# A change to a kernel

A Trainium2 kernel in Tile. Each change is traced through the code before it is run; then its result is given, and at the end why.

## The inputs

From the reference program:

~~~python
D_MODEL = 2048
BATCH = 1
SEQ = 256
DEPTH = 1
N_META = 16
BLOCK_Q = 128
ATT_HEAD_DIM = 64
ATT_V_DIM = 2 * ATT_HEAD_DIM
ATT_WIDTH = D_MODEL // 2
N_ATT_HEADS = ATT_WIDTH // ATT_V_DIM
CONV_WIDTH = D_MODEL // 2
CONV_K = 3
N_BRANCH = 2
QK_WIDTH = N_ATT_HEADS * 2 * ATT_HEAD_DIM
IN_WIDTH = 3 * QK_WIDTH + 3 * CONV_WIDTH
D_FF = ((8 * D_MODEL // 3 + 255) // 256) * 256
RMS_EPS = 1e-6
NEG_INF = -1e30
kernel_name = "hybrid_diffattn_shortconv_macaron"
_drawn_inputs = setup_inputs
def setup_inputs(seed: int = 0) -> dict:
    key = jax.random.key(seed)
    ks = jax.random.split(key, 24)
    D, F = D_MODEL, D_FF
    def nrm(k, shape, scale):
        return jax.random.normal(k, shape, jnp.float32) * scale
    def gain(k, shape):
        return 1.0 + 0.02 * jax.random.normal(k, shape, jnp.float32)
    return {
        "x": nrm(ks[0], (BATCH, SEQ, D), 1.0),
        "meta_tokens": nrm(ks[1], (N_META, D), 1.0),
        "norm_ffn1": gain(ks[2], (DEPTH, D)),
        "ffn1_w_gu": nrm(ks[3], (DEPTH, D, 2 * F), D ** -0.5),
        "ffn1_w_down": nrm(ks[4], (DEPTH, F, D), F ** -0.5),
        "norm_mix": gain(ks[5], (DEPTH, D)),
        "w_in": nrm(ks[6], (DEPTH, D, IN_WIDTH), D ** -0.5),
        "conv_w": nrm(ks[7], (DEPTH, CONV_K, CONV_WIDTH), CONV_K ** -0.5),
        "lambda_q1": nrm(ks[8], (DEPTH, ATT_HEAD_DIM), 0.1),
        "lambda_k1": nrm(ks[9], (DEPTH, ATT_HEAD_DIM), 0.1),
        "lambda_q2": nrm(ks[10], (DEPTH, ATT_HEAD_DIM), 0.1),
        "lambda_k2": nrm(ks[11], (DEPTH, ATT_HEAD_DIM), 0.1),
        "subln": gain(ks[12], (DEPTH, ATT_V_DIM)),
        "w_branch": nrm(ks[13], (DEPTH, N_BRANCH, ATT_WIDTH, D), ATT_WIDTH ** -0.5),
        "w_gate": nrm(ks[14], (DEPTH, D, N_BRANCH * D), D ** -0.5),
        "w_out": nrm(ks[15], (DEPTH, D, D), D ** -0.5),
        "norm_ffn2": gain(ks[16], (DEPTH, D)),
        "ffn2_w_gu": nrm(ks[17], (DEPTH, D, 2 * F), D ** -0.5),
        "ffn2_w_down": nrm(ks[18], (DEPTH, F, D), F ** -0.5),
        "norm_final": gain(ks[19], (D,)),
    }
def setup_inputs(seed=0):
    import zlib
    import numpy as np
    out = dict(_drawn_inputs(seed))
    spreads = {}
    factors = {'norm_ffn1': 5.104,
     'norm_mix': 2.727,
     'lambda_k1': 8.0,
     'lambda_q2': 8.0,
     'subln': 8.0,
     'norm_ffn2': 8.0,
     'norm_final': 2.911}
    for name, (base, spread) in spreads.items():
        noise = np.random.default_rng([zlib.crc32(name.encode()), seed]).standard_normal(out[name].shape)
        drawn = base * np.exp(spread * noise) if base else spread * noise
        out[name] = __import__('jax').numpy.asarray(drawn.astype(out[name].dtype))
    for name, factor in factors.items():
        out[name] = (out[name] * factor).astype(out[name].dtype)
    return out
~~~

## The kernel

This version passes the check below. Parts that the changes do not touch are left out, as marked.

~~~python
import math
from contextlib import ExitStack
import concourse.bass as bass
import concourse.tile as tile
from concourse import mybir
from concourse._compat import with_exitstack
from concourse.masks import make_identity
F32 = mybir.dt.float32
F32R = mybir.dt.float32r
AF = mybir.ActivationFunctionType
ALU = mybir.AluOpType
AX = mybir.AxisListType
P = 128
D = 2048
SEQ = 256
NMETA = 16
T = SEQ + NMETA
F = 5632
DC = D // P
GC = 4
GW = GC * P
W2 = D // 2
NH = 8
HD = 64
EPS = 1e-6
NEG = -1e30
LAM_INIT = 0.8 - 0.6 * math.exp(-0.3 * 0)
KB = 2
W_BUFS = 3
ST_BUFS = 4
LB = 2
N_ACT = 24
N_AUX = 3
EVICT_AT = 1
WARM = 7
WARM_PREP = 2
HOLD = 6
LATER_AT = (4, 6)
GATES = ("DDDSDSDS", 2, {(2, 1): 3, (4, 1): 5, (6, 1): 7}, ())
FFN2_FIRST = ("DDDDSSDS", 1, {(3, 0): 4, (3, 1): 5, (6, 0): 7}, (4, 5))
FFN2 = ("DDSDSSDS", 1, {(1, 1): 2, (3, 0): 4, (3, 1): 5, (6, 0): 7}, (2, 4, 5))
AHEAD = 2
@with_exitstack
def decoder_layer(ctx: ExitStack, tc: tile.TileContext, t, out):
    nc = tc.nc
    const = ctx.enter_context(tc.tile_pool(name="const", bufs=1))
    wpool = ctx.enter_context(tc.tile_pool(name="w", bufs=W_BUFS))
    apool = ctx.enter_context(tc.tile_pool(name="a", bufs=N_ACT))
    aux = ctx.enter_context(tc.tile_pool(name="aux", bufs=N_AUX))
    tmp = ctx.enter_context(tc.tile_pool(name="tmp", bufs=2))
    psum = ctx.enter_context(tc.tile_pool(name="ps", bufs=8, space=bass.MemoryType.PSUM))
    def bank(name):
        return psum.tile([P, 512], F32, tag="acc", name=name)
    def wide(shape, name):
        return tmp.tile(shape, F32, tag="wide", bufs=4, name=name)
    ident = const.tile([P, P], F32, name="ident")
    make_identity(nc, ident)
    ones = const.tile([P, P], F32, name="ones")
    nc.vector.memset(ones, 1.0)
    warm = bank("warm")
    def keep_warm(n):
        for _ in range(n):
            nc.tensor.matmul(warm[:, :P], ones, ones, start=True, stop=True)
    keep_warm(WARM)
    grow = const.tile([DC, P], F32, name="grow")
    x = t["x"][0]
    xm = apool.tile([P, 2 * P], F32, tag="act", name="xm")
    xin = [[apool.tile([P, W2], F32, tag="act", name=f"xin{q}{i}") for i in range(2)] for q in range(2)]
    x_load = []
    def load_x(c, n):
        q, cs = c // NH, slice(c % NH * P, (c % NH + n) * P)
        for i in range(2):
            x_load[:] = [
                nc.sync.dma_start(out=xin[q][i][:, cs], in_=x[i * P : (i + 1) * P, c * P : (c + n) * P]).ins
            ]
    load_x(0, 2)
# ... lines 77 to 79 left out
    NV = 2 * DC + 3 * NH + 1
    vrows = const.tile([NV, P], F32, name="vrows")
    G_MIX, G_FFN2, G_CONV, G_SUB = 0, DC, 2 * DC, NV - 1
    lamv = const.tile([P, 4, HD], F32, name="lamv")
    def load_vectors():
        for g0, src in ((G_MIX, t["norm_mix"][0]), (G_FFN2, t["norm_ffn2"][0])):
            nc.sync.dma_start(out=vrows[g0 : g0 + DC, :], in_=src.rearrange("(c p) -> c p", p=P))
        nc.sync.dma_start(
            out=vrows[G_CONV:G_SUB, :], in_=t["conv_w"][0].rearrange("k (c p) -> (k c) p", p=P)
        )
        nc.sync.dma_start(out=vrows[G_SUB:NV, :], in_=t["subln"])
        for i, n in enumerate(("lambda_q1", "lambda_k1", "lambda_q2", "lambda_k2")):
            nc.sync.dma_start(out=lamv[:, i, :], in_=t[n][0:1, :].to_broadcast([P, HD]))
    mask = const.tile([P, T], F32, name="mask")
    nc.vector.memset(mask, 0.0)
# ... lines 95 to 105 left out
    gain1 = const.tile([P, DC], F32, name="gain1")
    nc.vector.tensor_copy(gain1, gp[:, :DC])
    vec = const.tile([P, NV], F32, name="vec")
    def col(i):
        return vec[:, i : i + 1]
    lam = const.tile([P, 1], F32, name="lam")
    subg = const.tile([P, 1], F32, name="subg")
    def make_vec():
        vp = bank("vp")
        nc.tensor.transpose(vp[:, :NV], vrows, ident[:NV, :NV])
        nc.vector.tensor_copy(vec, vp[:, :NV])
    def make_lam():
        lprod = tmp.tile([P, 2, HD], F32, tag="lprod", bufs=1, name="lprod")
        nc.vector.tensor_mul(lprod, lamv[:, 0:4:2, :], lamv[:, 1:4:2, :])
        ldot = const.tile([P, 2], F32, name="ldot")
        nc.vector.tensor_reduce(out=ldot, in_=lprod, axis=AX.X, op=ALU.add)
        lexp = const.tile([P, 2], F32, name="lexp")
        nc.scalar.activation(lexp, ldot, AF.Exp)
        nc.vector.tensor_sub(lam, lexp[:, 0:1], lexp[:, 1:2])
        nc.vector.tensor_scalar_add(lam, lam, LAM_INIT)
        nc.vector.tensor_scalar_mul(subg, col(G_SUB), 1.0 - LAM_INIT)
    sF = [apool.tile([P, GC, T], F32, tag="act", name=f"s{g}") for g in range(DC // GC)]
    def s(c, t0, t1=T):
        return sF[c // GC][:, c % GC, t0:t1]
    class Act:
        def __init__(self, name, chunks, width):
            self.width = width
            self.tiles = [
                apool.tile([P, 2, 2, width], F32R, tag="act", name=f"{name}{g}") for g in range(chunks // 2)
            ]
        def both(self, c, t0, t1):
            return self.tiles[c // 2][:, c % 2, :, t0:t1]
        def part(self, c, lo, t0, t1):
            return self.tiles[c // 2][:, c % 2, lo, t0:t1]
    def split(act, g, src):
        for k in range(2):
            tl, f = act.tiles[2 * g + k], src[:, 2 * k : 2 * k + 2, :]
            nc.scalar.copy(out=tl[:, :, 0, :], in_=f)
            nc.vector.tensor_sub(tl[:, :, 1, :], f, tl[:, :, 0, :].bitcast(F32))
    def gain_split(h, c, gain):
        w = h.width
        hi, lo = h.part(c, 0, 0, w), h.part(c, 1, 0, w)
        a = nc.scalar.mul(hi, s(c, T - w), gain)
        b = nc.vector.scalar_tensor_tensor(
            out=lo, in0=s(c, T - w), scalar=gain, in1=hi.bitcast(F32), op0=ALU.mult, op1=ALU.subtract
        )
        return a.ins, b.ins
    class Norm:
        def __init__(self, n0, name):
            self.n0, self.name, self.ssq = n0, name, None
        def add(self, c):
            first = self.ssq is None
            if first:
                self.ssq = tmp.tile([P, T], F32, tag="ssq", bufs=1, name="ssq")
            sq = self.ssq if first else tmp.tile([P, T], F32, tag="sq", name="sq")
            nc.scalar.activation(sq[:, self.n0 :], s(c, self.n0), AF.Square)
            if not first:
                self.last = nc.vector.tensor_add(self.ssq[:, self.n0 :], self.ssq[:, self.n0 :], sq[:, self.n0 :])
        def end(self):
            n0 = self.n0
            ps = bank("ssq_ps")
            nc.tensor.matmul(ps[:, n0:T], ones, self.ssq[:, n0:], start=True, stop=True)
            ms = tmp.tile([P, T], F32, tag="ms", bufs=1, name="ms")
            first = nc.vector.tensor_scalar(ms[:, n0:], ps[:, n0:T], 1.0 / D, EPS, op0=ALU.mult, op1=ALU.add)
            if n0 == 0 and self.name == "1":
                ahead_of_split[:] = [first.ins]
            self.rstd = tmp.tile([P, T], F32, tag="rstd", bufs=1, name="rstd")
            rsqrt(self.rstd[:, n0:], ms[:, n0:], [P, T - n0], self.name)
        def end_tok(self):
            ms = const.tile([P, 2], F32, name="tms" + self.name)
            for i in range(2):
                ps = bank("ssq_ps")
                nc.tensor.matmul(
                    ps[:, :1], self.ssq[:, NMETA + i * P : NMETA + (i + 1) * P], ones[:, 0:1], start=True, stop=True
                )
                nc.vector.tensor_scalar(ms[:, i : i + 1], ps[:, :1], 1.0 / D, EPS, op0=ALU.mult, op1=ALU.add)
            self.rtok = const.tile([P, 2], F32, name="rtok" + self.name)
            rsqrt(self.rtok, ms, [P, 2], "t" + self.name)
    def rsqrt(out_, ms, shape, name):
        a = tmp.tile([P, T], F32, tag="rsa", bufs=1, name="rsa" + name)[:, : shape[1]]
        nc.scalar.activation(a, ms, AF.Sqrt)
        nc.vector.reciprocal(out_, a)
        nc.vector.tensor_mul(a, out_, out_)
        nc.vector.tensor_mul(a, a, ms)
        nc.vector.tensor_scalar(a, a, -0.5, 1.5, op0=ALU.mult, op1=ALU.add)
        nc.vector.tensor_mul(out_, out_, a)
    pending = []
    last_load, ahead_of_split = [], []
    side = []
    later = []
    ahead = []
    def step(use, ring=True):
        ahead.append((use, ring))
        while sum(r for _, r in ahead) > AHEAD:
            ahead.pop(0)[0]()
    def drain():
        while ahead:
            ahead.pop(0)[0]()
    def linear(act, chunks, w, k0, c0, t0, t1, name, evict, before=None, side_at=(5, 9, 13), after=None):
# ... lines 205 to 210 left out
        acc = [bank(f"{name}_{j}") for j in range(GC)]
        ready = {}
        for b, b1 in zip(starts, starts[1:] + [len(chunks)]):
            blk = chunks[b:b1]
            r0 = (k0 + blk[0]) * P
            wh = wpool.tile([P, kb, GW], F32R, tag="wh", name="wh")
            wl = wpool.tile([P, kb, GW], F32R, tag="wl", name="wl")
            m = len(blk)
            if before is not None or b % nl == 0:
                st = wpool.tile([P, LB * kb, GW], F32, tag="st", bufs=ST_BUFS, name="st")
# ... lines 221 to 267 left out
        flush()
        pending.append(lambda: evict(acc))
    def total(ps, n):
        if 2 * n > 512:
            return ps[:, :n]
        b = tmp.tile([P, SEQ], F32, tag="half", name="half")
        nc.scalar.copy(out=b[:, :n], in_=ps[:, n : 2 * n])
        nc.vector.tensor_add(b[:, :n], ps[:, :n], b[:, :n])
        return b[:, :n]
    def flush():
        while pending:
            pending.pop(0)()
    def linear_tok(ops, chunks, k0, name, evict, side_at=(5, 9, 13), hold=0, after=None):
        (_, _, w0, c0), (_, _, w1, c1) = ops
        nk = len(chunks)
        acc, held = [], []
        def products(b, i, q, wh, wl):
            ps, act = acc[i][q], ops[q][0]
            c, first, last = chunks[b], b == 0, b == nk - 1
            t0 = ops[q][1] + i * P
            hi, lo = act.part(c, 0, t0, t0 + P), act.part(c, 1, t0, t0 + P)
            nc.tensor.matmul(ps, hi, wh[:, q, :], start=first, stop=False)
            nc.tensor.matmul(ps, lo, wh[:, q, :], start=False, stop=False)
            nc.tensor.matmul(ps, hi, wl[:, q, :], start=False, stop=last)
        def use(b, wh, wl):
            if b == 0:
                acc.extend([bank(f"{name}{i}{q}") for q in range(2)] for i in range(2))
            for i in range(2):
                if i and b >= nk - hold:
                    held.append((b, wh, wl))
                    continue
                for q in range(2):
                    products(b, i, q, wh, wl)
            if after is not None:
                after(b)
            if b == EVICT_AT:
                flush()
            if b in LATER_AT and later:
                later.pop(0)()
            if b in side_at and side:
                side.pop(0)()
            if b < nk - 1:
                return
            flush()
            if not hold:
                pending.append(lambda: evict(acc))
                return
            for q in range(2):
                evict(0, q, acc[0][q])
            for q in range(2):
                for h in held:
                    products(h[0], 1, q, h[1], h[2])
                evict(1, q, acc[1][q])
        for b, c in enumerate(chunks):
            if b % 2 == 0:
                st = wpool.tile([P, 2, 2, GW], F32, tag="st", bufs=ST_BUFS, name="st")
                r0 = (k0 + c) * P
                rows = [w[r0 : r0 + 2 * P, :].rearrange("(c p) f -> p c f", p=P) for w in (w0, w1)]
                if w1 is w0 and c1 == c0 + GW:
                    nc.sync.dma_start(out=st.rearrange("p c q f -> p c (q f)"), in_=rows[0][:, :, c0 : c0 + 2 * GW])
                else:
                    for q, cq in enumerate((c0, c1)):
                        nc.sync.dma_start(out=st[:, :, q, :], in_=rows[q][:, :, cq : cq + GW])
            wh, wl = parts(st[:, b % 2], held=b >= nk - hold)
            step(lambda b=b, wh=wh, wl=wl: use(b, wh, wl))
    part_last = []
    def parts(src, n=2, held=False):
        wh, wl = (
            tmp.tile([P, 1, GW], F32R, tag="sc", name=nm) if n == 1
            else (apool.tile([P, 2, GW], F32R, tag="act", name=nm) if held else wpool.tile([P, 2, GW], F32R, tag=nm, name=nm))
# ... lines 338 to 340 left out
        with ExitStack() as order:
            if n == 1 and part_last:
                for ins in part_last:
                    order.enter_context(tc.issue_after(ins))
            part_last[:] = [nc.scalar.copy(out=wh, in_=src).ins]
            part_last.append(nc.vector.tensor_sub(wl, src, wh.bitcast(F32)).ins)
        return wh, wl
    ng = F // GW
    halves = [list(range(0, (ng + 1) // 2)), list(range((ng + 1) // 2, ng))]
    def gate_up(h, half, w_gu, norm, n0, before=None):
        n = T - n0
        m = Act("m", len(half) * GC, n)
        for gi, g in enumerate(half):
            sg = wide([P, GC, T], "sg")
            def gate(pg, sg=sg):
                rstd = norm.rstd[:, n0:]
                for j in range(GC):
                    gt = tmp.tile([P, T], F32, tag="gt", name="gt")
                    nc.vector.tensor_mul(gt[:, :n], total(pg[j], n), rstd)
                    nc.scalar.activation(gt[:, :n], gt[:, :n], AF.Silu)
                    nc.vector.tensor_mul(sg[:, j, :n], gt[:, :n], rstd)
            def up(pu, sg=sg, gi=gi):
                for j in range(GC):
                    nc.vector.tensor_mul(sg[:, j, :n], total(pu[j], n), sg[:, j, :n])
                split(m, gi, sg[:, :, :n])
            linear(h, list(range(DC)), w_gu, 0, g * GW, 0, n, "pg", gate, before=before)
            before = None
            linear(h, list(range(DC)), w_gu, 0, F + g * GW, 0, n, "pu", up)
        return m
    class Mixed:
        def __init__(self, act, g0, in_aux):
            self.act, self.g0, self.in_aux, self.sums = act, g0, in_aux, {}
        def renorm(self, p, norm, kind):
            f = tmp.tile([P, 2, SEQ], F32, tag="sc", name="hnf")
            for k in range(2):
                c = 2 * p + k
                nc.vector.scalar_tensor_tensor(
                    out=f[:, k, :], in0=s(c, NMETA), scalar=col(self.g0 + c), in1=norm.rstd[:, NMETA:],
                    op0=ALU.mult, op1=ALU.mult,
                )
            tl = apool.tile([P, 2, 2, SEQ], F32R, tag="act", name=f"hn{p}")
            self.act.tiles.append(tl)
            nc.scalar.copy(out=tl[:, :, 0, :], in_=f)
            nc.vector.tensor_sub(tl[:, :, 1, :], f, tl[:, :, 0, :].bitcast(F32))
            if kind == "S":
                self.combine(p, f)
        def sum(self, p):
            f = tmp.tile([P, 2, SEQ], F32, tag="sc", name="sf")
            for k in range(2):
                c = 2 * p + k
                nc.vector.tensor_scalar_mul(f[:, k, :], s(c, NMETA), col(self.g0 + c))
            self.combine(p, f)
        def combine(self, p, f):
            a11, a12, a21, a22 = (f[:, c, i * P : (i + 1) * P] for i in range(2) for c in range(2))
            q = tmp.tile([P, 4, P], F32, tag="sc", name="sums")
            nc.vector.tensor_sub(q[:, 0, :], a21, a22)
            nc.vector.tensor_sub(q[:, 1, :], q[:, 0, :], a11)
            nc.vector.tensor_sub(q[:, 2, :], a11, a21)
            nc.vector.tensor_add(q[:, 3, :], a12, q[:, 1, :])
            sp = (aux if self.in_aux else apool).tile([P, 4, 2, P], F32R, tag="act", name=f"sp{p}")
            nc.scalar.copy(out=sp[:, :, 0, :], in_=q)
            nc.vector.tensor_sub(sp[:, :, 1, :], q, sp[:, :, 0, :].bitcast(F32))
            self.sums[p] = [[sp[:, k, lo, :] for lo in range(2)] for k in range(4)]
        def block(self, c, i):
            return [self.act.part(c, lo, i * P, (i + 1) * P) for lo in range(2)]
    def linear_mix(plan, a, w, cols, name, done):
        kinds, turn_at, sums_at, by_load = plan
        nd, ns = kinds.count("D"), kinds.count("S")
        left = {k: 2 * nd * (k in "234x") + ns * (k != "x") for k in "1234567x"}
        ps = {}
        def product(k, left_op, wh, wl):
            first = k not in ps
            if first:
                ps[k] = bank(name + k)
            left[k] -= 1
            hi, lo = left_op
            nc.tensor.matmul(ps[k], hi, wh, start=first, stop=False)
            nc.tensor.matmul(ps[k], lo, wh, start=False, stop=False)
            nc.tensor.matmul(ps[k], hi, wl, start=False, stop=left[k] == 0)
            if left[k] == 0:
                done(k, ps[k])
        def use(p, n, products):
            for k, left_op, wh, wl in products:
                product(k, left_op, wh, wl)
            if p == turn_at and later:
                later.pop(0)()
            if n == (1 if kinds[p] == "D" else 3):
                if p == 0:
                    flush()
                if side:
                    side.pop(0)()
        def load(p):
            st = wpool.tile([P, 2, 2, GW], F32, tag="st", bufs=ST_BUFS, name="st")
            rows = w[2 * p * P : (2 * p + 2) * P, :].rearrange("(c p) f -> p c f", p=P)
            for q in range(2):
                nc.sync.dma_start(out=st[:, :, q, :], in_=rows[:, :, cols[q] : cols[q] + GW])
            if kinds[p] == "S":
                if not by_load:
                    t13s[p] = wpool.tile([P, 2, GW], F32, tag="tt", bufs=2, name="t13")
                elif p not in by_load:
                    t13s[p] = aux.tile([P, 2, GW], F32, tag="act", name="t13")
                t24s[p] = wpool.tile([P, 2, GW], F32, tag="tt", bufs=2, name="t24")
            return st
        def sums(k):
            st, t13, t24 = loaded[k], t13s[k], t24s[k]
            if k not in by_load:
                nc.vector.tensor_add(t13, st[:, 0, :, :], st.rearrange("p c q f -> p q c f")[:, 1, :, :])
            nc.vector.tensor_add(t24[:, 0, :], t13[:, 0, :], st[:, 1, 1, :])
            nc.vector.tensor_add(t24[:, 1, :], t24[:, 0, :], st[:, 1, 0, :])
        t13s, t24s = {}, {}
        def prefetch(p):
            t13 = t13s[p] = aux.tile([P, 2, GW], F32, tag="act", name="t13")
            rows = w[2 * p * P : (2 * p + 2) * P, :].rearrange("(c p) (q f) -> p c q f", p=P, q=2)
            fs = slice(cols[0], cols[0] + GW)
            nc.gpsimd.dma_start(out=t13, in_=rows[:, 0, :, fs])
            nc.gpsimd.dma_start(out=t13, in_=rows[:, :, 1, fs], accum_op=ALU.add)
        far = 2 if by_load else 1
        loaded = {k: load(k) for k in range(far)}
        for p, kind in enumerate(kinds):
            for k in by_load:
                if k == p + 4 or (p == 0 and k < 4):
                    prefetch(k)
            st = loaded[p]
            (a11, a21), (a12, a22) = ([a.block(2 * p + c, i) for i in range(2)] for c in range(2))
            if kind == "D":
                tiles = [
                    (st[:, c], (("2", a1, 0), ("3", a1, 1), ("4", a2, 0), ("x", a2, 1)))
                    for c, (a1, a2) in enumerate(((a11, a21), (a12, a22)))
                ]
            else:
                s1, s2, s3, s4 = a.sums[p]
                tiles = [
                    (st[:, 1, 1:2, :], (("3", s4, 0),)),
                    (st[:, :, 0, :], (("1", a11, 0), ("2", a12, 1))),
                    (t24s[p], (("6", s2, 0), ("4", a22, 1))),
                    (t13s[p], (("5", s1, 0), ("7", s3, 1))),
                ]
            for n, (src, products) in enumerate(tiles):
                if n == 1 and p + far < len(kinds):
                    loaded[p + far] = load(p + far)
                wh, wl = parts(src, src.shape[1])
# ... lines 482 to 484 left out
                products = [(k, left_op, wh[:, j, :], wl[:, j, :]) for k, left_op, j in products]
                step(lambda p=p, n=n, products=products: use(p, n, products), src.shape[1] > 1)
    def mixed(plan, a, w, cols, name, end):
        ev = {}
        def done(k, ps):
            if k == "x":
                ev["u"] = wide([P, 2, GW], "u2x")
                nc.scalar.copy(out=ev["u"][:, 1, :], in_=ps)
            elif k == "3":
                ev["p3"] = ps
            elif k == "1":
                ev["e"], ev["g"] = wide([P, 2, GW], "cup"), wide([P, 2, GW], "cgate")
                nc.scalar.copy(out=ev["e"][:, 0, :], in_=ps)
            if k in "x31":
                return
            up, gt, u = ev["e"], ev["g"], ev["u"]
            if k == "2":
                nc.vector.tensor_add(gt[:, 0, :], ps, up[:, 0, :])
            elif k == "6":
                nc.vector.tensor_add(u[:, 0, :], ps, up[:, 0, :])
            elif k == "4":
                nc.vector.tensor_add(gt[:, 1, :], ps, u[:, 0, :])
            elif k == "5":
                nc.vector.tensor_sub(up[:, 0, :], ps, u[:, 0, :])
                nc.vector.tensor_add(up[:, 1, :], up[:, 0, :], u[:, 1, :])
                nc.vector.tensor_add(up[:, 0, :], ev["p3"], up[:, 0, :])
            elif k == "7":
                nc.vector.tensor_add(gt[:, 1, :], ps, gt[:, 1, :])
                nc.vector.tensor_sub(up[:, 1, :], up[:, 1, :], ps)
                pending.append(lambda: end(gt, up))
        linear_mix(plan, a, w, cols, name, done)
    def gate_up_mix(plan, a, norm, w_gu, g, m, gi):
        def end(gt, up):
            for i in range(2):
                r = norm.rtok[:, i : i + 1]
                nc.scalar.activation(gt[:, i, :], gt[:, i, :], AF.Silu, scale=r)
                nc.vector.scalar_tensor_tensor(
                    out=up[:, i, :], in0=up[:, i, :], scalar=r, in1=gt[:, i, :], op0=ALU.mult, op1=ALU.mult
                )
            for k in range(2):
                later.append(lambda k=k: back(m, 2 * gi + k, up, k))
        mixed(plan, a, w_gu, (g * GW, F + g * GW), "pg", end)
    def back(act, g, mt, k):
        pt = bank("mt_ps")
        for c in range(2):
            for i in range(2):
                nc.tensor.transpose(
                    pt[:, (2 * c + i) * P : (2 * c + i + 1) * P], mt[:, i, (2 * k + c) * P : (2 * k + c + 1) * P], ident
                )
        tl, f = act.tiles[g], pt.rearrange("p (c t) -> p c t", c=2)
        nc.scalar.copy(out=tl[:, :, 0, :], in_=f)
        nc.vector.tensor_sub(tl[:, :, 1, :], f, tl[:, :, 0, :].bitcast(F32))
# ... lines 537 to 539 left out
    def prep_meta(g):
        if not pm:
            pm.append(bank("pm"))
            for j in range(2):
                nc.tensor.transpose(pm[0][:, j * P : (j + 1) * P], xm[:, j * P : (j + 1) * P], ident)
        for j in range(2):
            cols = pm[0][:, j * P : (j + 1) * P].rearrange("p (t g) -> p g t", t=NMETA)
            nc.vector.tensor_copy(sF[g][:, j:GC:2, :NMETA], cols[:, 2 * g : 2 * g + 2, :])
    def prep(c):
        pt = bank("pt")
        q, cs = c // NH, slice(c % NH * P, (c % NH + 1) * P)
        for i in range(2):
            turned.append(nc.tensor.transpose(pt[:, i * P : (i + 1) * P], xin[q][i][:, cs], ident).ins)
        if c % GC == 0:
            prep_meta(c // GC)
        with ExitStack() as order:
            if c in (2, 3):
                order.enter_context(tc.issue_after(split_of[1]))
            v = nc.vector.tensor_copy(s(c, NMETA), pt[:, :SEQ])
        a, b = gain_split(h1, c, gain1[:, c : c + 1])
        split_of.append(b)
        return a, v.ins
    X_LOADS = {2: (2, 2), 4: (4, 4), 8: (8, 4), 10: (12, 4)}
# ... lines 563 to 584 left out
    def after1(c):
        gain_split(h2, c, col(G_MIX + c))
        norm2.add(c)
        if c == DC - 1:
            side.append(norm2.end)
    for half in halves:
# ... lines 591 to 596 left out
        for c in range(0, DC, GC):
            def down(pd, c=c, final=half is halves[-1]):
                for j in range(GC):
                    nc.vector.scalar_tensor_tensor(
                        out=s(c + j, 0), in0=pd[j][:, :T], scalar=0.5, in1=s(c + j, 0), op0=ALU.mult, op1=ALU.add
                    )
                    if final:
                        after1(c + j)
# ... lines 605 to 609 left out
    vA = apool.tile([P, NH, P], F32, tag="act", name="vA")
    nc.vector.memset(vA, 0.0)
    vN = [apool.tile([P, 2, GC, P], F32, tag="act", name=f"vN{g}") for g in range(2)]
    oN = [apool.tile([P, 2, GC, P], F32, tag="act", name=f"oN{g}") for g in range(2)]
    osq = const.tile([P, 2, NH], F32, name="osq")
    def qk_evict(dst, g, n0, nm):
        def f(ps):
            tl = apool.tile([P, GC, T - n0], F32, tag="act", name=f"{nm}T{g}")
            for j in range(GC):
                nc.vector.tensor_mul(tl[:, j, :], total(ps[j], T - n0), norm2.rstd[:, n0:])
            dst[g] = tl
        return f
# ... lines 622 to 627 left out
            def meta():
                pa = bank("pa")
                for j in range(GC):
                    nc.tensor.transpose(pa[:NMETA, j * P : (j + 1) * P], vt[:, j, :NMETA], ident)
                nc.vector.tensor_copy(vA[:NMETA, g * GC : (g + 1) * GC, :].rearrange("p c v -> p (c v)"), pa[:NMETA, :])
            def real(i):
                pv = bank("pv")
                for j in range(GC):
                    nc.tensor.transpose(pv[:, j * P : (j + 1) * P], vt[:, j, NMETA + i * P : NMETA + (i + 1) * P], ident)
                nc.scalar.copy(out=vN[g][:, i, :, :].rearrange("p c v -> p (c v)"), in_=pv)
            def all_():
                meta()
                real(0)
                real(1)
            side.insert(0, all_)
        return f
    metaT = [const.tile([P, P], F32, name=f"aA{i}") for i in range(2)]
    for z in metaT:
        nc.vector.memset(z, 0.0)
    class Unit:
        def __init__(self, h, qt):
            self.h, self.qt, self.g, self.j = h, qt, h // GC, h % GC
        def scores(self):
            qt, g, j = self.qt, self.g, self.j
            nk = NMETA + (qt + 1) * P
            sc = tmp.tile([P, 2, T], F32, tag="sc", name="sc")
# ... lines 654 to 662 left out
            mx = tmp.tile([P, 2], F32, tag="mx", name="mx")
            nc.vector.tensor_reduce(out=mx, in_=sc[:, :, :nk], axis=AX.X, op=ALU.max, negate=True)
            sm = tmp.tile([P, 2], F32, tag="sm", name="sm")
# ... lines 666 to 669 left out
            rs = tmp.tile([P, 2], F32, tag="rs", name="rs")
# ... lines 671 to 677 left out
        def turn(self):
            qt, sc = self.qt, self.sc
            pa = bank("aT")
            nc.tensor.transpose(pa[:NMETA, 2 * P : 3 * P], sc[:, 0, :NMETA], ident)
            for i in range(qt + 1):
                nc.tensor.transpose(pa[:, i * P : (i + 1) * P], sc[:, 0, NMETA + i * P : NMETA + (i + 1) * P], ident)
            self.aA = metaT[(self.h * 2 + qt) % 2]
            nc.scalar.copy(out=self.aA[:NMETA, :], in_=pa[:NMETA, 2 * P : 3 * P])
            self.aB = tmp.tile([P, 2, P], F32, tag="aB", name="aB")
            nc.scalar.copy(
                out=self.aB[:, : qt + 1, :].rearrange("p i k -> p (i k)"), in_=pa[:, : (qt + 1) * P]
            )
        def values(self):
            h, qt, g, j = self.h, self.qt, self.g, self.j
            po = bank("po")
            nc.tensor.matmul(po[:, :P], self.aA, vA[:, h, :], start=True, stop=False)
            for i in range(qt + 1):
                nc.tensor.matmul(po[:, :P], self.aB[:, i, :], vN[g][:, i, j, :], start=False, stop=i == qt)
            nc.vector.tensor_copy(oN[g][:, qt, j, :], po[:, :P])
            junk = tmp.tile([P, P], F32, tag="junk", bufs=1, name="junk")
            nc.scalar.activation(junk, oN[g][:, qt, j, :], AF.Square, accum_out=osq[:, qt, h : h + 1])
    ya = Act("ya", NH, SEQ)
    ors = const.tile([P, 2 * NH], F32, name="ors")
    def att_norm():
        oms = const.tile([P, 2 * NH], F32, name="oms")
        nc.vector.tensor_scalar(
            oms, osq.rearrange("p a b -> p (a b)"), 1.0 / P, EPS, op0=ALU.mult, op1=ALU.add
        )
        rsqrt(ors, oms, [P, 2 * NH], "o")
    yf = [None, None]
    def att_out(h):
        def f():
            g, j = h // GC, h % GC
            if j == 0:
                yf[g] = wide([P, GC, SEQ], "yf")
            pt = bank("yt")
            for qt in range(2):
                o = oN[g][:, qt, j, :]
                nc.vector.tensor_scalar_mul(o, o, ors[:, qt * NH + h : qt * NH + h + 1])
                nc.tensor.transpose(pt[:, qt * P : (qt + 1) * P], o, ident)
            nc.vector.tensor_scalar_mul(yf[g][:, j, :], pt[:, :SEQ], subg)
            if j == GC - 1:
                split(ya, g, yf[g])
        return f
    for g in range(2):
        linear(h2, allk, w_in, 0, W2 + g * GW, 0, T, "k", qk_evict(kT, g, 0, "k"))
        linear(h2, allk, w_in, 0, g * GW, NMETA, T, "q", qk_evict(qT, g, NMETA, "q"))
        linear(h2, allk, w_in, 0, 2 * W2 + g * GW, 0, T, "v", v_evict(g))
        if g == 0:
            units = [Unit(h, qt) for h in range(NH) for qt in range(2)]
            def att_step(i):
                def f():
                    if 0 <= i - 2 < len(units):
                        units[i - 2].values()
                    if 0 <= i - 1 < len(units):
                        units[i - 1].turn()
                    if i < len(units):
                        units[i].scores()
                return f
            side.extend(att_step(i) for i in range(len(units) + 2))
            side.append(att_norm)
            side.extend(att_out(h) for h in range(NH))
    n0 = NMETA - 2
    nu = T - n0
    yc = Act("yc", NH, SEQ)
    hg = Mixed(Act("hg", 0, SEQ), G_MIX, True)
    for g in range(2):
        cg = wide([P, GC, T], "cg")
        yv = apool.tile([P, GC, SEQ], F32, tag="act", name=f"yv{g}")
        def c_evict(ps, cg=cg):
            for j in range(GC):
                nc.vector.tensor_mul(cg[:, j, :nu], ps[j][:, :nu], norm2.rstd[:, n0:])
                nc.vector.tensor_mul(cg[:, j, :nu], cg[:, j, :nu], norm2.rstd[:, n0:])
        def u_evict(ps, cg=cg, yv=yv, g=g):
            def taps(j0):
                for j in (j0, j0 + 1):
                    nc.vector.tensor_mul(cg[:, j, :nu], ps[j][:, :nu], cg[:, j, :nu])
                    w = [col(G_CONV + k * NH + g * GC + j) for k in range(3)]
                    nc.vector.tensor_scalar_mul(yv[:, j, :], cg[:, j, 0:SEQ], w[0])
                    for k in (1, 2):
                        nc.vector.scalar_tensor_tensor(
                            out=yv[:, j, :], in0=cg[:, j, k : k + SEQ], scalar=w[k], in1=yv[:, j, :],
                            op0=ALU.mult, op1=ALU.add,
                        )
            taps(0)
            side.insert(0, lambda: taps(2))
        def b_evict(ps, yv=yv, g=g):
            for j in range(GC):
                nc.vector.tensor_mul(yv[:, j, :], yv[:, j, :], norm2.rstd[:, NMETA:])
                nc.vector.tensor_mul(yv[:, j, :], total(ps[j], SEQ), yv[:, j, :])
            split(yc, g, yv)
        kw = dict(side_at=(3, 6, 9, 12))
        linear(h2, allk, w_in, 0, 4 * W2 + g * GW, n0, T, "c", c_evict, **kw)
        for i, (m0, t0, nm, evict) in enumerate(((5 * W2, n0, "u", u_evict), (3 * W2, NMETA, "b", b_evict))):
            if g == 1:
                def after(k, i=i):
                    if k in (4, 7, 10, 13):
                        p = 4 * i + k // 3 - 1
                        hg.renorm(p, norm2, GATES[0][p])
                kw["after"] = after
            linear(h2, allk, w_in, 0, m0 + g * GW, t0, T, nm, evict, **kw)
    while side:
        side.pop(0)()
    mg = Act("mg", DC, SEQ)
    for d in range(D // GW):
        gt = []
        def g_end(*c, gt=gt):
            for v in c:
                nc.scalar.activation(v, v, AF.Sigmoid)
            gt.extend(c)
        def z_evict(acc, gt=gt, d=d):
            for br in range(2):
                for i in range(2):
                    nc.vector.tensor_mul(gt[br][:, i, :], acc[i][br], gt[br][:, i, :])
            nc.vector.tensor_add(gt[0], gt[0], gt[1])
            for k in range(2):
                later.append(lambda k=k: back(mg, 2 * d + k, gt[0], k))
        mixed(GATES, hg, w_gate, [br * D + d * GW for br in range(2)], "g", g_end)
        linear_tok(
            [(y, 0, w_br[br], d * GW) for br, y in enumerate((ya, yc))], list(range(NH)), 0, "z", z_evict
        )
    h3 = Act("h3", DC, SEQ)
    hn = Mixed(h3, G_FFN2, False)
    norm3 = Norm(NMETA, "3")
    sT = [[apool.tile([P, W2], F32, tag="act", name=f"sT{i}{q}") for q in range(2)] for i in range(2)]
    def turn(d, i):
        pt = bank("st_ps")
        for j in range(GC):
            nc.tensor.transpose(pt[:, j * P : (j + 1) * P], s(d * GC + j, NMETA + i * P, NMETA + (i + 1) * P), ident)
        nc.scalar.copy(out=sT[i][d // 2][:, d % 2 * GW : (d % 2 + 1) * GW], in_=pt)
    for d in range(D // GW):
        def o_evict(ps, d=d):
            for j in range(GC):
                c = d * GC + j
                for k in range(2):
                    nc.vector.tensor_add(s(c, NMETA), ps[j][:, k * SEQ : (k + 1) * SEQ], s(c, NMETA))
                gain_split(h3, c, col(G_FFN2 + c))
                norm3.add(c)
            side.extend(lambda p=p: hn.sum(p) for p in ((), (2,), (4, 5), (7,))[d])
            if d == D // GW - 1:
                side.append(norm3.end_tok)
            side.extend(lambda d=d, i=i: turn(d, i) for i in range(2))
        linear(mg, allk, w_out, 0, d * GW, 0, SEQ, "o", o_evict)
    gfin = [apool.tile([P, W2], F32, tag="act", name=f"gfin{q}") for q in range(2)]
    fss = const.tile([P, 2, 2 * 2], F32, name="fss")
    fpart = const.tile([P, 2], F32, name="fpart")
    fr = const.tile([P, 2, 4], F32, name="fr")
    def finish_part(i):
        nc.vector.tensor_reduce(out=fr[:, i, 3:4], in_=fss[:, i, 0:3], axis=AX.X, op=ALU.add)
        nc.vector.tensor_scalar(fpart[:, i : i + 1], fr[:, i, 3:4], 1.0 / D, EPS, op0=ALU.mult, op1=ALU.add)
    def finish(i, last):
        ms, a, r, n = (fr[:, i, k : k + 1] for k in range(4))
        nc.vector.tensor_scalar(ms, fss[:, i, 3:4], 1.0 / D, fpart[:, i : i + 1], op0=ALU.mult, op1=ALU.add)
        nc.scalar.activation(a, ms, AF.Sqrt)
        nc.vector.reciprocal(r, a)
        nc.vector.scalar_tensor_tensor(out=n, in0=r, scalar=ms, in1=r, op0=ALU.mult, op1=ALU.mult)
        nc.vector.tensor_scalar(n, n, -0.5, 1.5, op0=ALU.mult, op1=ALU.add)
        nc.vector.tensor_mul(a, r, n)
        rows = out[i * P : (i + 1) * P, :]
        for u, q in ((0, 1), (0, 0), (1, 0), (1, 1)) if i else ((0, None), (1, None)):
            cs = slice(0, W2) if q is None else slice(q * GW, (q + 1) * GW)
            on_act = q == 0 or (q is None and u == 0)
            y = last if u and q else sT[i][u][:, cs]
            if on_act:
                nc.scalar.mul(y, y, a)
            else:
                nc.vector.tensor_scalar(y, y, r, n, op0=ALU.mult, op1=ALU.mult)
            eng = nc.scalar if on_act and i else nc.sync
            eng.dma_start(out=rows[:, u * W2 + cs.start : u * W2 + cs.stop], in_=y)
    w_gu, w_down = t["ffn2_w_gu"][0], t["ffn2_w_down"][0]
    thirds = [list(range(0, 4)), list(range(4, 8)), list(range(8, ng))]
    for half in thirds:
        m = Act("m", len(half) * GC, SEQ)
        for gi, g in enumerate(half):
            gate_up_mix(FFN2 if g else FFN2_FIRST, hn, norm3, w_gu, g, m, gi)
        final = half is thirds[-1]
        if final:
            for q in range(2):
                nc.gpsimd.dma_start(
                    out=gfin[q],
                    in_=t["norm_final"][q * W2 : (q + 1) * W2].rearrange("(o d) -> o d", o=1).to_broadcast([P, W2]),
                )
        for u in range(2):
            def down(i, q, ps, u=u, final=final):
                fs = slice(q * GW, (q + 1) * GW)
                v = sT[i][u][:, fs]
                nc.vector.scalar_tensor_tensor(out=v, in0=ps, scalar=0.5, in1=v, op0=ALU.mult, op1=ALU.add)
                if final:
                    k = u * 2 + q
                    sq = wide([P, GW], "fsq")
                    nc.scalar.activation(sq, v, AF.Square, accum_out=fss[:, i, k : k + 1])
                    y = wide([P, GW], "fy") if k == 3 and i else v
                    nc.vector.tensor_mul(y, v, gfin[u][:, fs])
                    if k == 1 and i:
                        nc.scalar.activation(fr[:, i, 3:4], fss[:, i, 1:2], AF.Sqrt)
                    if k == 2:
                        finish_part(i)
                    if k == 3:
                        finish(i, y)
            hold = HOLD if final and u else 0
            linear_tok(
                [(m, 0, w_down, u * W2 + q * GW) for q in range(2)], list(range(len(half) * GC)), half[0] * GC, "pd",
                down if hold else lambda acc, down=down: [down(i, q, acc[i][q]) for q in range(2) for i in range(2)],
                hold=hold,
            )
    drain()
_INS = [
    "x", "meta_tokens", "norm_ffn1", "ffn1_w_gu", "ffn1_w_down", "norm_mix", "w_in", "conv_w", "lambda_q1",
    "lambda_k1", "lambda_q2", "lambda_k2", "subln", "w_branch", "w_gate", "w_out", "norm_ffn2", "ffn2_w_gu",
    "ffn2_w_down", "norm_final",
]
def kernel(**inputs):
    import numpy as _np
    import concourse.bacc as _bacc
    from concourse.bass_utils import run_bass_kernel_spmd as _run
    nc = _bacc.Bacc("TRN2", target_bir_lowering=False, num_devices=1, dynamic_dma_scratch_size=2048)
    arrays, args = {}, {}
    for name in _INS:
        a = _np.ascontiguousarray(inputs[name])
        arrays[f"in_{name}_dram"] = a
        args[name] = nc.dram_tensor(f"in_{name}_dram", a.shape, mybir.dt.from_np(a.dtype), kind="ExternalInput").ap()
    out = nc.dram_tensor("out_dram", (1, SEQ, D), F32, kind="ExternalOutput").ap()
    with tile.TileContext(nc) as tc:
        decoder_layer(tc, args, out[0])
    r = _run(nc, [arrays], core_ids=[0])
    return r.results[0]["out_dram"]
~~~

## The check

Each version is built for the chip and then run in the instruction-level simulator with its race detector on. The run must end, and the outputs must be finite and agree with the reference within bounds. A version can fail by a data race, a semaphore race, a deadlock, NaN or inf, wrong values, a read of memory that it has not written, or a refusal by the build. The simulator fills memory that was never written with NaN and refuses most reads of bytes that still belong to an earlier tile. Tile gives a tile its slot at its first write; tiles of one tag take their slots in the order in which the code first writes them, while other ready work may be reordered; a deadlock over slots is found when the kernel is built. The race detector takes semaphore waits and drains, with what follows from them, as order. Queue order serves between TensorE's matmuls and transposes, except in the row-tile case below; on another engine it does not order a compute instruction's write after an earlier compute instruction's read, whatever the distance. It also counts as data races, when nothing orders them, two engines on one PSUM bank and 32-partition quadrant, reads included; two matmuls from different row tiles of one tiling mode into one bank and quadrant; and two Pool instructions in which different Q7 cores both read or both write the same 16 partitions, the cores being counted from each operand's start partition. A wait on an engine's compute instruction covers its earlier compute instructions. Most reads of SBUF or PSUM bytes last written under another tensor's name are refused, padding included.

## Change 1, to the kernel above

~~~diff
--- before.py
+++ after.py
@@ -39,6 +39,8 @@
 GATES = ("DDDSDSDS", 2, {(2, 1): 3, (4, 1): 5, (6, 1): 7}, ())
 FFN2_FIRST = ("DDDDSSDS", 1, {(3, 0): 4, (3, 1): 5, (6, 0): 7}, (4, 5))
 FFN2 = ("DDSDSSDS", 1, {(1, 1): 2, (3, 0): 4, (3, 1): 5, (6, 0): 7}, (2, 4, 5))
+DOWN = ("DDSDSDSD", None, {(1, 1): 2, (3, 1): 4, (5, 1): 6}, ())
+DOWN_LAST = ("DDDSDS", 1, {(2, 1): 3, (4, 1): 5}, ())
 AHEAD = 2
 @with_exitstack
 def decoder_layer(ctx: ExitStack, tc: tile.TileContext, t, out):
@@ -390,6 +392,11 @@
                 c = 2 * p + k
                 nc.vector.tensor_scalar_mul(f[:, k, :], s(c, NMETA), col(self.g0 + c))
             self.combine(p, f)
+        def sum_of_parts(self, p):
+            f = tmp.tile([P, 2, SEQ], F32, tag="sc", name="mf")
+            hi, lo = (self.act.tiles[p][:, :, k, :].bitcast(F32) for k in range(2))
+            nc.vector.tensor_add(f, hi, lo)
+            self.combine(p, f)
         def combine(self, p, f):
             a11, a12, a21, a22 = (f[:, c, i * P : (i + 1) * P] for i in range(2) for c in range(2))
             q = tmp.tile([P, 4, P], F32, tag="sc", name="sums")
@@ -403,7 +410,7 @@
             self.sums[p] = [[sp[:, k, lo, :] for lo in range(2)] for k in range(4)]
         def block(self, c, i):
             return [self.act.part(c, lo, i * P, (i + 1) * P) for lo in range(2)]
-    def linear_mix(plan, a, w, cols, name, done):
+    def linear_mix(plan, a, w, cols, name, done, k0=0):
         kinds, turn_at, sums_at, by_load = plan
         nd, ns = kinds.count("D"), kinds.count("S")
         left = {k: 2 * nd * (k in "234x") + ns * (k != "x") for k in "1234567x"}
@@ -431,9 +438,12 @@
                     side.pop(0)()
         def load(p):
             st = wpool.tile([P, 2, 2, GW], F32, tag="st", bufs=ST_BUFS, name="st")
-            rows = w[2 * p * P : (2 * p + 2) * P, :].rearrange("(c p) f -> p c f", p=P)
-            for q in range(2):
-                nc.sync.dma_start(out=st[:, :, q, :], in_=rows[:, :, cols[q] : cols[q] + GW])
+            rows = w[(k0 + 2 * p) * P : (k0 + 2 * p + 2) * P, :].rearrange("(c p) f -> p c f", p=P)
+            if cols[1] == cols[0] + GW:
+                nc.sync.dma_start(out=st.rearrange("p c q f -> p c (q f)"), in_=rows[:, :, cols[0] : cols[0] + 2 * GW])
+            else:
+                for q in range(2):
+                    nc.sync.dma_start(out=st[:, :, q, :], in_=rows[:, :, cols[q] : cols[q] + GW])
             if kinds[p] == "S":
                 if not by_load:
                     t13s[p] = wpool.tile([P, 2, GW], F32, tag="tt", bufs=2, name="t13")
@@ -844,6 +854,34 @@
                 nc.vector.tensor_scalar(y, y, r, n, op0=ALU.mult, op1=ALU.mult)
             eng = nc.scalar if on_act and i else nc.sync
             eng.dma_start(out=rows[:, u * W2 + cs.start : u * W2 + cs.stop], in_=y)
+    def down_mix(plan, a, w, k0, u, end):
+        v = [[sT[i][u][:, q * GW : (q + 1) * GW] for q in range(2)] for i in range(2)]
+        ev = {}
+        def half_of(ps, out_, other, op1=ALU.add, by=0.5):
+            nc.vector.scalar_tensor_tensor(out=out_, in0=ps, scalar=by, in1=other, op0=ALU.mult, op1=op1)
+        def done(k, ps):
+            if k == "1":
+                ev["p1"] = wide([P, 2, GW], "dp")
+                nc.scalar.mul(ev["p1"][:, 0, :], ps, 0.5)
+                nc.vector.tensor_add(v[0][0], v[0][0], ev["p1"][:, 0, :])
+            elif k == "6":
+                half_of(ps, ev["p1"][:, 0, :], ev["p1"][:, 0, :])
+                nc.vector.tensor_add(v[1][0], v[1][0], ev["p1"][:, 0, :])
+            elif k == "5":
+                e = ev["p1"][:, 1, :]
+                half_of(ps, e, ev["p1"][:, 0, :], ALU.subtract)
+                for i in range(2):
+                    nc.vector.tensor_add(v[i][1], v[i][1], e)
+            elif k == "7":
+                half_of(ps, v[1][0], v[1][0])
+                half_of(ps, v[1][1], v[1][1], by=-0.5)
+            else:
+                i, q = {"2": (0, 0), "3": (0, 1), "4": (1, 0), "x": (1, 1)}[k]
+                half_of(ps, v[i][q], v[i][q])
+            ev[k] = True
+            if all(n in ev for n in "1234567x"):
+                pending.append(end)
+        linear_mix(plan, a, w, (u * W2, u * W2 + GW), "pd", done, k0)
     w_gu, w_down = t["ffn2_w_gu"][0], t["ffn2_w_down"][0]
     thirds = [list(range(0, 4)), list(range(4, 8)), list(range(8, ng))]
     for half in thirds:
@@ -857,29 +895,47 @@
                     out=gfin[q],
                     in_=t["norm_final"][q * W2 : (q + 1) * W2].rearrange("(o d) -> o d", o=1).to_broadcast([P, W2]),
                 )
+        ma = Mixed(m, 0, True)
         for u in range(2):
-            def down(i, q, ps, u=u, final=final):
-                fs = slice(q * GW, (q + 1) * GW)
+            def score(i, q, u=u):
+                fs, k = slice(q * GW, (q + 1) * GW), u * 2 + q
                 v = sT[i][u][:, fs]
+                sq = wide([P, GW], "fsq")
+                nc.scalar.activation(sq, v, AF.Square, accum_out=fss[:, i, k : k + 1])
+                y = wide([P, GW], "fy") if k == 3 and i else v
+                nc.vector.tensor_mul(y, v, gfin[u][:, fs])
+                if k == 1 and i:
+                    nc.scalar.activation(fr[:, i, 3:4], fss[:, i, 1:2], AF.Sqrt)
+                if k == 2:
+                    finish_part(i)
+                if k == 3:
+                    finish(i, y)
+            def down(i, q, ps, u=u, final=final, score=score):
+                v = sT[i][u][:, q * GW : (q + 1) * GW]
                 nc.vector.scalar_tensor_tensor(out=v, in0=ps, scalar=0.5, in1=v, op0=ALU.mult, op1=ALU.add)
                 if final:
-                    k = u * 2 + q
-                    sq = wide([P, GW], "fsq")
-                    nc.scalar.activation(sq, v, AF.Square, accum_out=fss[:, i, k : k + 1])
-                    y = wide([P, GW], "fy") if k == 3 and i else v
-                    nc.vector.tensor_mul(y, v, gfin[u][:, fs])
-                    if k == 1 and i:
-                        nc.scalar.activation(fr[:, i, 3:4], fss[:, i, 1:2], AF.Sqrt)
-                    if k == 2:
-                        finish_part(i)
-                    if k == 3:
-                        finish(i, y)
-            hold = HOLD if final and u else 0
-            linear_tok(
-                [(m, 0, w_down, u * W2 + q * GW) for q in range(2)], list(range(len(half) * GC)), half[0] * GC, "pd",
-                down if hold else lambda acc, down=down: [down(i, q, acc[i][q]) for q in range(2) for i in range(2)],
-                hold=hold,
-            )
+                    score(i, q)
+            ops = [(m, 0, w_down, u * W2 + q * GW) for q in range(2)]
+            chunks = list(range(len(half) * GC))
+            if final and u == 0:
+                side.append(lambda: None)
+                side.extend(lambda p=p: ma.sum_of_parts(p) for p in (3, 5))
+                down_mix(
+                    DOWN_LAST, ma, w_down, half[0] * GC, u,
+                    lambda score=score: [score(i, q) for q in range(2) for i in range(2)],
+                )
+            elif u == 0:
+                side.append(lambda: None)
+                side.extend(lambda p=p: ma.sum_of_parts(p) for p in (2, 4, 6))
+                linear_tok(
+                    ops, chunks, half[0] * GC, "pd",
+                    lambda acc, down=down: [down(i, q, acc[i][q]) for q in range(2) for i in range(2)],
+                    side_at=(3, 7, 11),
+                )
+            elif not final:
+                down_mix(DOWN, ma, w_down, half[0] * GC, u, lambda: None)
+            else:
+                linear_tok(ops, chunks, half[0] * GC, "pd", down, hold=HOLD)
     drain()
 _INS = [
     "x", "meta_tokens", "norm_ffn1", "ffn1_w_gu", "ffn1_w_down", "norm_mix", "w_in", "conv_w", "lambda_q1",
~~~

### Trace

1. The diff, in order.
 - Constants `DOWN` (8 pairs, S at 2, 4, 6) and `DOWN_LAST` (6 pairs, S at 3, 5).
 - `sum_of_parts`: reads an `m` tile, writes `f` (tmp, tag "sc"), calls `combine`, which takes "sc" and an aux "act" tile.
 - `linear_mix`: new `k0`, row offset in `load`, one merged DMA when the columns adjoin.
 - `down_mix`: adds the seven products and x into `sT`, through a "wide" tile.
 - The loop over thirds: `score` is split from `down`; u=0 nonfinal stays `linear_tok` with `side_at=(3, 7, 11)`; u=1 nonfinal and final u=0 use `down_mix`; final u=1 keeps `hold=HOLD`.
 - Parts of `linear_mix` and `parts` are left out (482-484, 338-340), so where `sums_at` is consulted is not visible; nothing below guesses beyond the dictionary's use by `GATES`.

2. `sum_of_parts`. `act.tiles[p][:, :, k, :]` on `[P, 2, 2, width]` keeps the chunk and picks hi or lo. Tile p holds chunks 2p and 2p+1, so `f` is `[P, 2, 256]`, the shape `combine` slices. F32R is read through `bitcast(F32)` in SBUF, as `split` does. The blocks a11, a12 (i=0), a21, a22 (i=1) match `a.block(2 * p + c, i)`.

3. Are `a.sums[p]` present when the loop unpacks them? The previous plan ends with S at pair 7. After its last step, `ahead` keeps (7,2) and (7,3), each with ring 1. Use (7,3) has n==3 and pops one side item: the new `lambda: None`. Nonfinal: b=3, 7, 11 then pop sums of 2, 4, 6, all run well before `down_mix` is entered, since only b=14 and 15 remain queued. Final: use (0,1) pops the sum of 3, use (1,1) that of 5. Use (1,1) runs when step (2,1) is appended, one iteration before pair 3 unpacks `a.sums[3]`. Older side items from the o stage are few (at most a sum, `end_tok` and turns), and the first third has 32 mix pops to consume them. The keys exist.

4. Are the `m` tiles written before these sums? Nonfinal: tile 6 belongs to gi=3, k=0. `end` is flushed at b=1 and fills `later`; `LATER_AT = (4, 6)` runs back for tiles 6 and 7, and the sum of 6 comes at b=11. Tiles 2 and 4 were written during the gi=2 and gi=3 mixes. Final: flush comes at use (0,1), before its side pop. The sum of 3 reads tile 3, from gi=1, written in the gi=2 mix. Use (1,0) runs back(4), use (1,1) runs back(5) ahead of its side pop, then the sum of 5 reads tile 5. `later` is tested before `side` in `use`, which settles it. `DOWN` has turn_at `None`, and `later` is already empty there.

5. Algebra and completion order. `mixed` gives C11=p1+p2, u=p1+p6, C12=p3+p5-u, C21=p4+u+p7, C22=x+p5-u-p7. In `down_mix`: "1" adds .5p1 to v00; "6" turns the slot into .5u and adds it to v10; "5" forms .5p5-.5u and adds it to v01 and v11; "7" adds .5p7 to v10 and -.5p7 to v11; 2, 3, 4, x go to their own block. All terms agree. The order needed is 1, 6, 5. `DOWN`: `left["1"]`=3, so 1 ends at (6,1), 6 at (6,2), 5 and 7 at (6,3). 2, 3, 4 have 2*5+3=13, x 10; all end at (7,1), with x last, so the no-op end is appended once. `DOWN_LAST`: nd=4, ns=2; x ends at (4,1), then 3, 1, 2, 6, 4, 5, 7 in pair 5; 7 is last and appends the scores.

6. Weights. `k0 = half[0] * GC` is in chunks and is multiplied by P: for the last third 32 chunks, pairs to 5 reach chunk 43, rows up to 5632 = F. The merged DMA has `[P, 2, 1024]` on both sides. Gates use columns 2048 apart and gate/up 5632 apart, so they keep the old branch. `sums` reads `loaded[k]`: (1,1):2, with `load(2)` issued at n==1 of pair 1 because far is 1. `DOWN_LAST` (4,1):5 is the same.

7. PSUM banks. At pair 0 of `DOWN`, four banks 2, 3, 4, x join the four pending ones of u=0, eight in all; flush at (0,1) reads those out. Pair 2 then opens 1, 6, 5, 7: eight, with no transpose bank wanted since `later` and `side` are empty. In `DOWN_LAST` the two `mt_ps` banks come at pair 1, beside four open; S banks first come at pair 3. Each group owns its bank, starts with `start=first`, and is read only after its last matmul. No bank is asked for with all eight held.

8. Tag "sc", two slots. Could `f` and `q` meet the `wh`, `wl` of a one-column part, whose matmuls are deferred? Nonfinal sums run in `linear_tok`, whose parts all have n=2. The previous mix's (7,0) use is popped when (7,3) is appended, so its pair is finished with. Final sums are emitted by step (2,1), ahead of the (3,0) parts. `q` is read by its copy and subtraction right away. No circle.

9. Aux, three slots. Nonfinal: sp2, sp4, sp6 take three after the last t13 of the preceding mix was read by its parts. They are read at the latest by use (6,3), emitted before the next mix's `prefetch(2)`; the GpSimd DMA waits for that slot's release. By then only (7,0) and (7,1) are deferred, and they read `m` and not aux. With `by_load` empty, t13 and t24 are the two "tt" slots; those of pair 2 are read at (2,2) and (2,3), before sums at (3,1). Final: sp3 and sp5 fit.

10. "act" slots. The sums do not use apool. At the end: held 12, m 6, sT 4, gfin 2, that is 24 = N_ACT, and h3 with its sums has no reader left. "wide": one `dp`, whose halves are each written before being read; `fsq` and `fy` as before. No tag grows, so no space sum is due.

11. Operand rules. Every `half_of` has one PSUM input (`ps`) and one SBUF input; the Trainium skill allows VectorE at most one tensor from PSUM. `nc.scalar.mul` reads PSUM and writes SBUF. All start at partition 0. ScalarE's write of `ev["p1"][:, 0, :]` followed by the vector add crosses engines; it is a tracked tile access that Tile gives a semaphore.

12. Scores. Final u=0 scores run at flush b=1 of u=1, after every product was added to `sT`. They fill `fss` columns 0 and 1 and the Sqrt scratch; `finish_part` at k=2 reads 0:3 afterwards. `score=score` and `u=u` bind the right round. `down` for u=1 calls its own `score`.

13. Values. The sum of hi and lo restores nearly the whole fp32 value, and `combine` splits again, so error stays like that of the existing seven-product layers.

14. Weighing. No fault was found. The riskiest new access is the sum of 5 reading tile 5 in the last third, closed by `later.pop(0)()` preceding `side.pop(0)()` in `use` at p==1; next is the aux rotation, closed by step 9. The remaining doubt is the left-out lines and the slot order. The forecast is a pass.

Verdict before the run: it passes the check (chance of passing: 87 in 100).

### Result

The version passed the check. It also gave the right result on a Trainium2 chip.

## Why change 1 passed

A near version read memory that it had not written, or went out of bounds:

~~~text
RuntimeError: Attempt to read data for sbuf tensor m5_19004 (id: 2458) accessed memory that's potentially conflicting with
  - m7_16916 (line 136, id: 2076)
~~~

From that version to this one:

~~~diff
--- before.py
+++ after.py
@@ -919,4 +919,5 @@
             chunks = list(range(len(half) * GC))
             if final and u == 0:
+                side.append(lambda: None)
                 side.extend(lambda p=p: ma.sum_of_parts(p) for p in (3, 5))
                 down_mix(
@@ -925,4 +926,5 @@
                 )
             elif u == 0:
+                side.append(lambda: None)
                 side.extend(lambda p=p: ma.sum_of_parts(p) for p in (2, 4, 6))
                 linear_tok(
~~~

Each side item must run after the transposes that fill its `m` tile. When the final third appends its items, `ahead` still holds uses (7,2) and (7,3) of the previous mix. Use (7,3) pops one item, because `n == (1 if kinds[p] == "D" else 3)`. With `side.append(lambda: None)` that pop takes the no-op. Use (0,1) then flushes and runs the sum of 3. Use (1,0) runs back for tile 4, and use (1,1) runs back for tile 5, then the sum of 5.

Without the no-op each pop comes one item early: (7,3) takes the sum of 3 and (0,1) the sum of 5. At (0,1) `flush()` has only put the two backs in `later`, and `DOWN_LAST` has `turn_at` 1, so tile 5 is still unwritten. The near run was refused on `m5_19004`, whose bytes still belonged to `m7_16916`. The reader is likely the `tensor_add` in `sum_of_parts`, since only the final third sums pair 5. The deciding rule, from the checker, is that most reads of SBUF bytes last written under another tile's name are refused. On a chip the early sum would take stale bytes (not run).

The no-op of the earlier thirds guards less. Without it the sum of 6 would move to b=7, still after its back at b=4.

The trace in hindsight. The forecast was right. Step 3 decided it by giving the pop at (7,3) to `lambda: None`, and step 4 by placing back(5) before the sum of 5 in use (1,1). Step 14 names the riskiest access correctly, but the line it credits also stands in the near version, where the pop came at p=0. The placement in step 3 is what protects it. The result settles the doubt about left-out lines and slot order for this build: the simulator accepted it, and the chip run gave the right result. The availability of the S-pair weight sums in steps 6 and 9 rested partly on the left-out lines of `linear_mix`.

To carry over. When a change queues work into a list popped by deferred uses, count the pops still owed by the previous layer, and match each item to the pop that runs it and to the step that writes its tile.
